# A change to a kernel

A Trainium2 kernel in raw Bass. Each change is traced through the code before it is run; then its result is given, and at the end why.

## The inputs

From the reference program:

~~~python
D_MODEL = 1024
BATCH = 1
SEQ = 256
DEPTH = 2
HEAD_DIM = 64
EPS = 1e-6
N_BRANCH = 3
CONV_WIDTH = D_MODEL
CONV_KERNEL = 31
RET_HEADS = 4
RET_QK_DIM = D_MODEL // RET_HEADS
RET_V_DIM = 2 * RET_QK_DIM
RET_CHUNK = 128
RET_THETA = 10000.0
ATTN_HEADS = D_MODEL // HEAD_DIM
ATTN_KV_HEADS = 4
ATTN_WINDOW = 128
ATTN_BLOCK = 128
ROPE_THETA = 500000.0
ROPE_DIM = HEAD_DIM // 4
IN_SPLITS = (
    2 * CONV_WIDTH,
    CONV_WIDTH,
    RET_HEADS * RET_QK_DIM,
    RET_HEADS * RET_QK_DIM,
    RET_HEADS * RET_V_DIM,
    RET_HEADS * RET_V_DIM,
    ATTN_HEADS * HEAD_DIM,
    ATTN_KV_HEADS * HEAD_DIM,
    ATTN_KV_HEADS * HEAD_DIM,
    ATTN_HEADS * HEAD_DIM,
    N_BRANCH * D_MODEL,
)
IN_WIDTH = sum(IN_SPLITS)
DEPTH_2 = 1
GRID_W = 64
CTX_LEN = 256
MIX_WIDTH = D_MODEL
RWKV_WIDTH = MIX_WIDTH // 2
HEAD_SIZE = 64
RWKV_HEADS = RWKV_WIDTH // HEAD_SIZE
FNET_WIDTH = MIX_WIDTH - RWKV_WIDTH
FNET_GROUPS = 8
FNET_GROUP_W = FNET_WIDTH // FNET_GROUPS
N_DIR = 2
def setup_inputs(seed=0):
    out = dict(first_inputs(seed))
    for name, value in second_inputs(seed + 1).items():
        if name != "x":
            out[name + "_2"] = value
    return out
def setup_inputs(seed=0):
    import zlib
    import numpy as np
    out = dict(_drawn_inputs(seed))
    spreads = {}
    factors = {'conv_b': 4.675,
     'conv_ln_g': 6.711,
     'conv_ln_b': 8.0,
     'q_norm_g': 8.0,
     'k_norm_g': 8.0,
     'attn_sink': 8.0,
     'b_ada_2': 3.519,
     'w2_decay_2': 8.0,
     'a0_2': 3.234,
     'a2_iclr_2': 4.086,
     'r_k_2': 7.064,
     'k_k_2': 4.815,
     'k_a_2': 4.4,
     'gn_g_2': 8.0,
     'gn_b_2': 31.885,
     'b_fno_2': 27.397,
     'b_router_2': 28.086,
     'b1_2': 27.611,
     'b2_2': 8.0,
     'ln2_b_2': 2.806}
    for name, (base, spread) in spreads.items():
        noise = np.random.default_rng([zlib.crc32(name.encode()), seed]).standard_normal(out[name].shape)
        drawn = base * np.exp(spread * noise) if base else spread * noise
        out[name] = __import__('jax').numpy.asarray(drawn.astype(out[name].dtype))
    for name, factor in factors.items():
        out[name] = (out[name] * factor).astype(out[name].dtype)
    return out
~~~

## The kernel

This version passes the check below. Parts that the changes do not touch are left out, as marked.

~~~python
from contextlib import ExitStack
import numpy as np
import concourse.bass as bass
from concourse import mybir
ALU = mybir.AluOpType
ACT = mybir.ActivationFunctionType
F32 = mybir.dt.float32
AX_X = mybir.AxisListType.X
P = 128
D = 1024
DC = D // P
T = 256
TC = T // P
DEPTH = 2
UNIT = 512
RING = 3
EPS = 1e-6
class Signal:
    def __init__(self, ctx, nc, name, per=0, unit=1, base=0):
        self.sem = None if nc is None else ctx.enter_context(nc.semaphore(name))
        self.name, self.per, self.unit, self.base, self.n = name, per, unit, base, 0
    def at(self, turn, n):
        return self.base + n * self.unit + (0 if turn is None else turn * (self.per * self.unit))
    def now(self, turn):
        return self.at(turn, self.n)
    def one(self):
        self.n += 1
        return self.unit
def follow(before, marks, per):
    after = Signal(None, None, before.name, per, before.unit, before.base + marks * before.unit)
    after.sem = before.sem
    return after
CONST = {}
CONST_WIDTH = 0
for _name, _width in (("ones", P), ("ident", P), ("blk64", P), ("perm", P), ("dup", 2 * P), ("cosR", T), ("sinR", T),
                      ("cosA", T), ("sinA", T), ("ahead", TC * T), ("behind", TC * T), ("window", TC * T), ("pick", 2)):
# ... lines 37 to 44 left out
    part = np.arange(P)
# ... lines 46 to 49 left out
    half = ROPE_DIM // 2
# ... lines 51 to 60 left out
    turned = (inside < 2 * half)[:, None]
    put("cosA", np.where(turned, np.cos(ang), 1.0))
    put("sinA", np.where(turned, np.where(inside < half, -1.0, 1.0)[:, None] * np.sin(ang), 0.0))
    first = part[:, None] + P * np.arange(TC)[None, :]
# ... lines 65 to 83 left out
PAR = {}
PAR_WIDTH = 0
for _name, _width in (("norm_g", DC), ("b_gate", 3 * DC), ("conv_b", DC), ("ln_g", DC), ("ln_b", DC),
                      ("dw", DC * TAPS), ("decay", 2 * RET_HEADS), ("qg", 1), ("kg", 1), ("sink", ATTN_HEADS)):
# ... lines 88 to 100 left out
ADA = 6
# ... lines 102 to 130 left out
    def sb(name, shape):
        g[name] = ctx.enter_context(nc.sbuf_tensor(name, [P] + shape, F32))
# ... lines 133 to 142 left out
    sb("par", [PAR_WIDTH])
# ... lines 144 to 152 left out
    sb("rows", [3, T])
# ... lines 154 to 160 left out
    spent = g["r_gate"][:, 0:8, :].rearrange("p (n s c) t -> p n s c t", n=2, s=2)
# ... lines 162 to 165 left out
    ones, blk64 = g["c"]("ones"), g["c"]("blk64")
# ... lines 167 to 180 left out
                mm = nc.tensor.matmul(g["bank"][4][32 * q:32 * q + 32, :, :].rearrange("p a b -> p (a b)"),
                                      g["cond"][:, 2 * q + k, :], w[:, 2 * q + k, :], start=(k == 0), stop=(k == 1))
# ... lines 183 to 188 left out
            mm = nc.tensor.matmul(g["bank"][5][:, 0, 2 * n:2 * n + 2], g["weighed"][:, 0, n // 2, (n % 2) * P:(n % 2 + 1) * P],
                                  g["c"]("pick"), start=True, stop=True)
        mm.then_inc(g["ada_done"].sem, g["ada_done"].one())
    def bank_of(p):
        before = p - PROJ_BANKS
# ... lines 194 to 236 left out
            pe.wait_ge(g["x_squared"].sem, g["x_squared"].at(l, c // 2 + 1))
        mm = nc.tensor.matmul(stat[0], ones, g["b_buf"][:, c, :], start=(c == 0), stop=(c == DC - 1))
    mm.then_inc(g["x_sum"].sem, g["x_sum"].one())
    pe.wait_ge(g["cond_ready"].sem, 1)
    ada(0)
    pe.wait_ge(g["h_ready"].sem, g["h_ready"].at(l, 1))
# ... lines 243 to 251 left out
    pe.wait_ge(g["conv_folded"].sem, g["conv_folded"].at(l, 1))
# ... lines 253 to 257 left out
    pe.wait_ge(g["conv_centred"].sem, g["conv_centred"].at(l, 1))
# ... lines 259 to 265 left out
            pe.wait_ge(g["ret_weighed"].sem, g["ret_weighed"].at(l, h))
# ... lines 267 to 271 left out
        mm.then_inc(g["ret_scores"].sem, g["ret_scores"].one())
    def ret_out(h):
        if h == 0:
            pe.wait_ge(g["ret_mean"].sem, g["ret_mean"].at(l, 1))
        pe.wait_ge(g["ret_weighed"].sem, g["ret_weighed"].at(l, h + 1))
        if h:
            pe.wait_ge(g["ret_o_out"].sem, g["ret_o_out"].at(l, h))
        for v in range(4):
            for j in range(TC):
                mm = nc.tensor.matmul(g["bank"][5 + v // 2][:, v % 2, :],
                                      g["rv"][:, j, h * RET_V + v * P:h * RET_V + (v + 1) * P],
                                      g["weighed"][:, h % 2, j, :], start=(j == 0), stop=(j == TC - 1))
        mm.then_inc(g["ret_o"].sem, g["ret_o"].one())
    def ret_var(h):
        pe.wait_ge(g["ret_centred"].sem, g["ret_centred"].at(l, h + 1))
        sums(stat[1], ones, lambda c: g["b_buf"][:, 4 * (h % 2) + c, :], 2).then_inc(
            g["ret_var"].sem, g["ret_var"].one())
# ... lines 289 to 310 left out
        mm.then_inc(g["qk_sum"].sem, g["qk_sum"].one())
    def qk_swap(n):
        pe.wait_ge(g["qk_normed"].sem, g["qk_normed"].at(l, n + 1))
        if n:
            pe.wait_ge(g["qk_ready"].sem, g["qk_ready"].at(l, n))
        src = g["ak"] if n == 4 else g["aq"][:, 2 * n:2 * n + 2, :]
        for j in range(2):
            mm = nc.tensor.matmul(sc[1][:, j, :], g["c"]("perm"), src[:, j, :], start=True, stop=True)
        mm.then_inc(g["qk_swapped"].sem, g["qk_swapped"].one())
# ... lines 320 to 323 left out
    pe.wait_ge(g["qk_ready"].sem, g["qk_ready"].at(l, 5))
# ... lines 325 to 328 left out
        mm.then_inc(g["k_twice"].sem, g["k_twice"].one())
# ... lines 330 to 333 left out
            pe.wait_ge(g["att_shift"].sem, g["att_shift"].at(l, 2 * c))
# ... lines 335 to 339 left out
        mm.then_inc(g["att_scores"].sem, g["att_scores"].one())
    def att_turn(h):
        pe.wait_ge(g["att_p"].sem, g["att_p"].at(l, h + 1))
        if h:
            pe.wait_ge(g["att_pt"].sem, g["att_pt"].at(l, h))
# ... lines 345 to 348 left out
        mm.then_inc(g["att_turned"].sem, g["att_turned"].one())
    def att_out(c):
        kv = c // 2
        pe.wait_ge(g["att_pt"].sem, g["att_pt"].at(l, 2 * c + 2))
# ... lines 353 to 356 left out
                mm = nc.tensor.matmul(g["bank"][7 if c % 2 else 3][side * 64:side * 64 + 64, 0, :],
                                      g["av"][:, j, kv * 64:kv * 64 + 64], g["probT"][:, side, j, :],
                                      start=(j == 0), stop=(j == TC - 1))
        mm.then_inc(g["att_o"].sem, g["att_o"].one())
# ... lines 361 to 373 left out
        mm = y_pair(Z_PAIRS + i, [Z_UNITS + i // 2], (i % 2) * 2 * P, g["a_buf"])
    def ret_piece(n):
        if n == 0:
            pe.wait_ge(g["ret_y"].sem, g["ret_y"].at(l, 4))
        group, row, side = n // 4, n // 2 % 2, n % 2
# ... lines 379 to 412 left out
        mm = y_pair(Z_PAIRS + 8 + i, [Z_UNITS + 6 + i // 2], (i % 2) * 2 * P, g["ao"])
    pe.wait_ge(g["merged"].sem, g["merged"].at(l, 1))
    for i in range(4):
        mm = y_pair(Z_PAIRS + 12 + i, [Z_UNITS + 8 + i // 2], (i % 2) * 2 * P, g["merged_buf"])
def hybrid_scalar(act, nc, g, l):
    par = g["par"]
    def take(p, out, func):
        act.wait_ge(g["z_done"].sem, g["z_done"].at(l, p + 1))
        nc.scalar.activation(out, g["bank"][p % PROJ_BANKS][:, :, :], func).then_inc(g["z_out"].sem, g["z_out"].one())
# ... lines 422 to 424 left out
            g["x_squared"].sem, g["x_squared"].one())
# ... lines 426 to 430 left out
        nc.scalar.activation(out, ssq, ACT.Sqrt, bias=g["eps"][:, 0:1], scale=1.0 / n).then_inc(
            g[signal].sem, g[signal].one())
    stat, rows = [g["bank"][7][:, 0, :], g["bank"][3][:, 0, :]], g["rows"]
    act.wait_ge(g["x_sum"].sem, g["x_sum"].at(l, 1))
    root(rows[:, 0, :], stat[0], D, "x_root")
    act.wait_ge(g["decay_sum"].sem, g["decay_sum"].at(l, 1))
    nc.scalar.activation(g["decays"][:, :, :], g["decays"][:, :, :], ACT.Exp, scale=-1.0).then_inc(
        g["decay_ready"].sem, g["decay_ready"].one())
# ... lines 439 to 453 left out
    act.wait_ge(g["conv_sum"].sem, g["conv_sum"].at(l, 2))
    root(rows[:, 1, :], stat[1], D, "conv_root")
    act.wait_ge(g["conv_normed"].sem, g["conv_normed"].at(l, 1))
# ... lines 457 to 559 left out
def hybrid_vector(dve, nc, g, l):
# ... lines 561 to 705 left out
    def att_shift(h):
# ... lines 707 to 777 left out
    last = l == DEPTH - 1
# ... lines 779 to 797 left out
def hybrid_loads(sp, nc, g, l):
    for n, (kind, u) in enumerate(SEQUENCE):
# ... lines 800 to 809 left out
        if kind == "ada":
            src = g["w_ada"][:, :, bass.ds(l * (ADA * UNIT) + u * UNIT, UNIT)]
        elif u < Z_UNITS:
            src = g["w_in"][bass.ds(l, 1), :, u * UNIT:(u + 1) * UNIT]
        else:
            name, i = next((x, u - Z_UNITS - a) for x, a, b in OUT_UNITS if a <= u - Z_UNITS < b)
            row, col = (D * (i % 2), UNIT * (i // 2)) if name == "w_ret_out" else (0, UNIT * i)
            src = g[name][bass.ds(l, 1), row:row + D, col:col + UNIT]
# ... lines 818 to 823 left out
DIRS = 2
DN = DIRS * NC
SHIFTED = 16
STEPS = T // C2
# ... lines 828 to 833 left out
LN_EPS, GN_EPS = 1e-5, 64e-5
ALPHA = 2.0 ** 0.25
LOG_W = -float(np.exp(-0.5))
SH1, SC1, GT1, SH2, SC2, GT2 = (DC * i for i in range(6))
# ... lines 838 to 843 left out
def mixer_constants():
# ... lines 845 to 857 left out
    part = np.arange(P)
# ... lines 859 to 866 left out
MIX_PAR = {}
# ... lines 868 to 873 left out
def mixer_parameters(ln0_g, ln0_b, b_ada, mu_shift, w0, a0, r_k, k_k, k_a, gn_g, gn_b, b_fno, ln1_g, ln1_b, ln2_g, ln2_b,
                     c, c_ctx):
    rows = [a.reshape(-1, P).T for a in (ln0_g, ln0_b, b_ada, mu_shift, w0, a0, r_k, k_k, k_a, gn_g, gn_b, b_fno,
# ... lines 877 to 879 left out
def mixer_signals(ctx, nc, g):
    for name, per, *more in (
# ... lines 882 to 891 left out
        ("mo_done", 4), ("mo_out", 4), ("res_squared", 1),
    ):
# ... lines 894 to 899 stand in the diff
        return g[name]
    sb("stack", [DC, 2 * T])
# ... lines 902 to 939 left out
def row(ap, n):
    return ap.unsqueeze(1).to_broadcast([P, n, ap.shape[-1]])
IN_ORDER = (1, 2, 3, 0, 1, 2, 3, 4)
IN_DONE = (4, 8, 10, 14, 18, 22, 26, 30)
def mixer_loads(sp, nc, g):
    for n, u in enumerate(IN_ORDER):
# ... lines 946 to 949 left out
        src = g["w_in2"][0, :, u * UNIT:(u + 1) * UNIT]
# ... lines 951 to 960 left out
def each_turn(g, turns, names):
    counts = [g[name] for name in names]
    for i in range(turns):
        before = [x.n for x in counts]
        yield i
        if i < turns - 1:
            for x, n in zip(counts, before):
                x.n = n
def chunk_start(lat, i, d):
    base = T if lat else 0
# ... lines 971 to 1009 left out
def norm_fold(dve, nc, g, half):
    src = g["xT"][:, :, :] if half else g["stack"][:, :, 0:T]
    fold = g["squares"][:, :, half * T:(half + 1) * T]
# ... lines 1013 to 1017 left out
def norm_centre(dve, nc, g, half):
    src = g["xT"][:, :, :] if half else g["stack"][:, :, 0:T]
# ... lines 1020 to 1025 left out
def norm_fold_squares(dve, nc, g, half):
    fold = g["squares"][:, :, half * T:(half + 1) * T]
# ... lines 1028 to 1033 left out
def norm_scale(dve, nc, g, half):
    mod, mp, side = g["mod"], g["mpar"], 1 - half
    gain, bias = (mp[:, MIX_PAR[name]:MIX_PAR[name] + DC] for name in ("ln0_g", "ln0_b"))
# ... lines 1037 to 1064 left out
def norm_affine(act, nc, g, half):
    cols = slice(half * T, (half + 1) * T)
    src = g["squares"] if half else g["stack"]
    act.wait_ge(g["ln_normed"].sem, g["ln_normed"].at(None, half + 1))
    for c in range(DC):
        ins = nc.scalar.activation(g["stack"][:, c, cols], src[:, c, cols], ACT.Identity,
                                   scale=g["affine"][:, 2 * half, c:c + 1], bias=g["affine"][:, 2 * half + 1, c:c + 1])
    ins.then_inc(g["h_done"].sem, g["h_done"].one())
def mixer_tensor(pe, nc, g):
    ones, blk64 = g["c"]("ones"), g["c"]("blk64")
    flat = [b[:, :, :].rearrange("p a b -> p (a b)") for b in g["bank"]]
    def slot(u):
# ... lines 1077 to 1376 left out
    def par(name, i=0):
        return mp[:, MIX_PAR[name] + i:MIX_PAR[name] + i + 1]
# ... lines 1379 to 1570 left out
def mixer_vector(dve, nc, g):
# ... lines 1572 to 1575 left out
    def par(name, i=0):
        return mp[:, MIX_PAR[name] + i:MIX_PAR[name] + i + 1]
# ... lines 1578 to 1780 left out
    first = g["mc"]("first").rearrange("p (d w) -> p d w", d=DIRS)
# ... lines 1782 to 1808 left out
    def step(turn):
        lat_, i = turn >= STEPS, turn % STEPS
        wide = 2 * C2 if lat_ else C2
        last = turn == 2 * STEPS - 1
# ... lines 1813 to 1891 left out
    for i in range(4):
# ... lines 1893 to 1898 left out
        both = xT[:, 2 * i:2 * i + 2, :]
# ... lines 1900 to 1902 left out
    v.tensor_scalar(g["lnrow"][:, 1, 0:T], g["bank"][0][:, 0, :], 1.0 / D, None, ALU.mult).then_inc(
        g["init_dve"].sem, g["init_dve"].one())
    dve.wait_ge(g["init_dve"].sem, g["init_dve"].now(None))
    v.tensor_tensor(xT[:, :, :], xT[:, :, :], row(g["lnrow"][:, 1, 0:T], DC), ALU.subtract).then_inc(
        g["init_dve"].sem, g["init_dve"].one())
    dve.wait_ge(g["init_dve"].sem, g["init_dve"].now(None))
    v.tensor_tensor(squares[:, :, 0:T], xT[:, :, :], xT[:, :, :], ALU.mult).then_inc(
# ... lines 1910 to 1912 left out
    dve.wait_ge(g["init_dve"].sem, g["init_dve"].now(None))
    v.tensor_tensor(xT[:, :, :], xT[:, :, :], row(g["lnrow"][:, 0, 0:T], DC), ALU.mult).then_inc(
# ... lines 1915 to 1923 stand in the diff
SLOTS = 64
# ... lines 1925 to 1963 stand in the diff
        return g[name]
    more = sb("ring2", [E_UNITS - RING, DC, UNIT])
    g["slots"] = [g["ring"][:, i] for i in range(RING)] + [more[:, i] for i in range(E_UNITS - RING)]
# ... lines 1967 to 1977 stand in the diff
        sb(name, [TC, JOBS])
    sb("top", [TC, 8])
# ... lines 1980 to 1998 left out
    sb("lin", [2, 2 * P])
    sb("sig", [2, 2 * P])
# ... lines 2001 to 2032 stand in the diff
                     (g["wr"][:, :, :], g["w_router"][0].rearrange("(k p) e -> p k e", p=P))):
# ... lines 2034 to 2057 stand in the diff
    nc.tensor.matmul(flat[5][:, 0:N_EXPERTS], tri, m[:, 0, :], start=True, stop=True)
    nc.tensor.matmul(flat[5][:, N_EXPERTS:2 * N_EXPERTS], ones, m[:, 0, :], start=True, stop=False)
    nc.tensor.matmul(flat[5][:, N_EXPERTS:2 * N_EXPERTS], tri, m[:, 1, :], start=False, stop=True)
    for t in range(TC):
        mm = nc.tensor.matmul(flat[5][:, 2 * N_EXPERTS:3 * N_EXPERTS], ones, m[:, t, :], start=(t == 0), stop=(t == 1))
    mm.then_inc(g["ranked"].sem, g["ranked"].one())
    pe.wait_ge(g["gates_set"].sem, g["gates_set"].at(None, 1))
# ... lines 2065 to 2074 stand in the diff
        for t in range(TC):
            for side in range(2):
                mm = nc.tensor.matmul(half(flat[6], side), g["sel"][:, t, :], g["h_tok"][:, t, side * UNIT:(side + 1) * UNIT],
                                      start=(t == 0), stop=(t == 1))
        return mm
    def turn_gathered():
# ... lines 2081 to 2111 stand in the diff
            for k in range(2):
                for b in range(2):
                    for side in range(2):
# ... lines 2115 to 2117 left out
                    if j == 3 and k == 1 and b == 0:
                        mm.then_inc(g["u_first"].sem, g["u_first"].one())
            mm.then_inc(g["e_unit"].sem, g["e_unit"].one())
        pe.wait_ge(g["sel_ready"].sem, g["sel_ready"].at(t, 1))
        gather().then_inc(g["ga_done"].sem, g["ga_done"].one())
        pe.wait_ge(g["ye_out"].sem, g["ye_out"].at(t, 0))
        pe.wait_ge(g["st_out"].sem, g["st_out"].at(t, 0))
# ... lines 2125 to 2129 left out
        pe.wait_ge(g["ga_out"].sem, g["ga_out"].at(t, 1))
        turn_gathered().then_inc(g["gb_done"].sem, g["gb_done"].one())
        pe.wait_ge(g["st_out"].sem, g["st_out"].at(t, 1))
        pe.wait_ge(g["hid_ready"].sem, g["hid_ready"].at(t, 1))
        for c in range(4):
            mm = nc.tensor.transpose(flat[7][:, c * P:(c + 1) * P], g["hid"][:, c::4], ident)
        mm.then_inc(g["ht_done"].sem, g["ht_done"].one())
        pe.wait_ge(g["ht_out"].sem, g["ht_out"].at(t, 1))
        for j in range(2):
            w = landed(4 + j)
            for c in range(4):
                for side in range(2):
                    at = c * D + side * UNIT
# ... lines 2143 to 2165 stand in the diff
            ins = nc.scalar.activation(g["h_tok"][:, t, b * UNIT:(b + 1) * UNIT], flat[2 * t + b], ACT.Copy)
        ins.then_inc(g["turned_out"].sem, g["turned_out"].one())
    act.wait_ge(g["top_set"].sem, g["top_set"].at(None, 1))
    for t in range(TC):
        ins = nc.scalar.activation(g["odds"][:, t, :], g["logit"][:, t, :], ACT.Exp, bias=g["few"][:, t, 0:1])
    ins.then_inc(g["odds_ready"].sem, g["odds_ready"].one())
    act.wait_ge(g["gates_turned"].sem, g["gates_turned"].at(None, 1))
    nc.scalar.activation(g["gT"][:, :], flat[7][0:N_EXPERTS, 0:T], ACT.Copy).then_inc(
        g["gates_out"].sem, g["gates_out"].one())
# ... lines 2175 to 2178 left out
    act.wait_ge(g["ga_done"].sem, g["ga_done"].at(None, 0))
    take_gathered().then_inc(g["ga_out"].sem, 1)
    act.wait_ge(g["gb_done"].sem, g["gb_done"].at(None, 0))
    take_rows().then_inc(g["gt_out"].sem, 1)
# ... lines 2183 to 2188 stand in the diff
            act.wait_ge(g["glu_ready"].sem, g["glu_ready"].at(t, b + 1))
            nc.scalar.activation(g["sig"][:, b, :], g["glu"][:, b, :], ACT.Sigmoid, scale=SIG_ALPHA).then_inc(
                g["sig_ready"].sem, g["sig_ready"].one())
        act.wait_ge(g["ga_done"].sem, g["ga_done"].at(t, 1))
        take_gathered().then_inc(g["ga_out"].sem, g["ga_out"].one())
        act.wait_ge(g["st_done"].sem, g["st_done"].at(t, 1))
        nc.scalar.activation(g["selgT"][:, :], flat[7][:, 0:T], ACT.Copy).then_inc(g["st_out"].sem, g["st_out"].one())
        act.wait_ge(g["gb_done"].sem, g["gb_done"].at(t, 1))
        take_rows().then_inc(g["gt_out"].sem, g["gt_out"].one())
        act.wait_ge(g["ht_done"].sem, g["ht_done"].at(t, 1))
        nc.scalar.activation(g["hidT"][:, :, :, :].rearrange("p c h s -> p (c h s)"), flat[7], ACT.Copy).then_inc(
# ... lines 2200 to 2224 stand in the diff
        ins = v.max(top[:, t, :], logit[:, t, :])
    ins.then_inc(g["e_dve"].sem, g["e_dve"].one())
    dve.wait_ge(g["e_dve"].sem, g["e_dve"].now(None))
    v.tensor_scalar(few[:, :, 0:1], top[:, :, 0:1], -1.0, None, ALU.mult).then_inc(g["top_set"].sem, g["top_set"].one())
# ... lines 2229 to 2328 left out
    turns = moe_turns(dve, g)
    glu, lin = g["glu"], g["lin"]
    with dve.Fori(0, turns) as t:
# ... lines 2332 to 2335 left out
        for b in range(2):
            if b == 0:
                dve.wait_ge(g["u_first"].sem, g["u_first"].at(t, 1))
            else:
                dve.wait_ge(g["e_unit"].sem, g["e_unit"].at(t, 4))
            both = flat[4 + b].rearrange("p (f s) -> p f s", s=2)
            v.tensor_scalar(glu[:, b, :], both[:, :, 0], LIMIT, None, ALU.min).then_inc(
                g["glu_ready"].sem, g["glu_ready"].one())
            v.tensor_scalar(lin[:, b, :], both[:, :, 1], LIMIT, -LIMIT, ALU.min, ALU.max).then_inc(
# ... lines 2345 to 2349 left out
                                   op1=ALU.mult).then_inc(g["moe_step"].sem, g["moe_step"].one())
        dve.wait_ge(g["moe_step"].sem, g["moe_step"].now(t))
        dve.wait_ge(g["sig_ready"].sem, g["sig_ready"].at(t, 2))
# ... lines 2353 to 2388 stand in the diff
def program(nc, w, out):
    with ExitStack() as ctx:
        shared = dict(w)
        shared["hybrid"] = shared["mixer"] = True
        shared["bank"] = [ctx.enter_context(nc.psum_tensor(f"bank{i}", [P, 2, T], F32)) for i in range(8)]
        for name, shape in (("ring", [RING, DC, UNIT]), ("xT", [DC, T]), ("shared_cons", [SHARED_CONST]), ("mod", [6 * DC, 2]),
                            ("mpar", [MIX_PAR_WIDTH]), ("eps3", [1])):
            shared[name] = ctx.enter_context(nc.sbuf_tensor(name, [P] + shape, F32))
        shared["c"] = lambda name: shared["shared_cons"][:, CONST[name][0]:CONST[name][1]]
# ... lines 2398 to 2404 stand in the diff
        hyb["c"] = lambda name: shared["c"](name) if CONST[name][1] <= SHARED_CONST else \
            hyb["cons"][:, CONST[name][0] - SHARED_CONST:CONST[name][1] - SHARED_CONST]
        hybrid_signals(ctx, nc, hyb)
        for name, shape in (("moec", [MOE_CONST_WIDTH]), ("wr", [DC, N_EXPERTS])):
            shared[name] = ctx.enter_context(nc.sbuf_tensor(name, [P] + shape, F32))
        mix = dict(shared)
# ... lines 2411 to 2415 left out
        mix["wf_zero"] = Signal(ctx, nc, "wf_zero", 2)
        mix["landed_b"] = [follow(s, DEPTH * s.per, mixer_units(i)) for i, s in enumerate(hyb["landed"])]
# ... lines 2418 to 2424 stand in the diff
        moe["e_landed"] = [follow(s, s.per, 1) for s in mix["landed_b"]] \
            + [Signal(ctx, nc, f"landed{i}", 1, 16) for i in range(RING, E_UNITS)]
# ... lines 2427 to 2434 left out
        def _(sp):
            sp.dma_start(shared["xT"][:, :, :], shared["x"]).then_inc(start_in.sem, start_in.one())
            sp.dma_start(shared["shared_cons"][:, :], shared["cons_dram"][:, 0:SHARED_CONST]).then_inc(
                start_in.sem, start_in.one())
            sp.dma_start(hyb["cons"][:, :], shared["cons_dram"][:, SHARED_CONST:CONST_WIDTH]).then_inc(start_in.sem, start_in.one())
            sp.dma_start(shared["mpar"][:, :], shared["mpar_dram"]).then_inc(start_in.sem, start_in.one())
            for l in each_turn(hyb, DEPTH, layer_names):
# ... lines 2442 to 2450 stand in the diff
                hybrid_pool(pool, nc, hyb, l)
            mixer_pool(pool, nc, mix, moe)
            moe_pool(pool, nc, moe)
        @block.scalar
        def _(act):
            act.wait_ge(eps_set.sem, 1)
            act.wait_ge(start_in.sem, start_in.at(None, 4))
            nc.scalar.activation(hyb["cond"][:, :, 0:2],
                                 shared["mpar"][:, MIX_PAR["cond"]:MIX_PAR["cond"] + 2 * DC].rearrange(
                                     "p (c s) -> p c s", s=2), ACT.Silu).then_inc(hyb["cond_ready"].sem, 1)
            for l in each_turn(hyb, DEPTH, layer_names):
                hybrid_scalar(act, nc, hyb, l)
            mixer_scalar(act, nc, mix)
            moe_scalar(act, nc, moe)
# ... lines 2465 to 2470 stand in the diff
            for l in each_turn(hyb, DEPTH, layer_names):
                hybrid_vector(dve, nc, hyb, l)
# ... lines 2473 to 2475 left out
        def _(pe):
            pe.sem_inc(hyb["y_done"].sem, hyb["y_done"].base)
# ... lines 2478 to 2513 left out
~~~

## The check

Each version is built for the chip and then run in the instruction-level simulator with its race detector on. The run must end, and the outputs must be finite and agree with the reference within bounds. A version can fail by a data race, a semaphore race, a deadlock, NaN or inf, wrong values, a read of memory that it has not written, or a refusal by the build. The simulator fills memory that was never written with NaN and refuses most reads of bytes that still belong to an earlier tile.

## Change 1, to the kernel above

~~~diff
--- before.py
+++ after.py
@@ -894,6 +894,7 @@
         g[name] = Signal(ctx, nc, name, per, *more)
     g["mix_in"] = Signal(ctx, nc, "mix_dma", 6, 16)
     g["ctx_in"] = Signal(ctx, nc, "ctx_in", 1, 16)
+    g["x_part"] = Signal(ctx, nc, "x_part", DC)
 def mixer_memory(ctx, nc, g):
     def sb(name, shape):
         g[name] = ctx.enter_context(nc.sbuf_tensor(name, [P] + shape, F32))
@@ -1915,9 +1916,10 @@
         g["init_dve"].sem, g["init_dve"].one())
     dve.wait_ge(g["init_dve"].sem, g["init_dve"].now(None))
     for c in range(DC):
-        ins = v.tensor_scalar(xT[:, c, :], xT[:, c, :], par("ln1_g", c), par("ln1_b", c), ALU.mult, ALU.add)
-    ins.then_inc(g["x_mixed"].sem, g["x_mixed"].one())
-    dve.wait_ge(g["x_mixed"].sem, g["x_mixed"].at(None, 1))
+        v.tensor_scalar(xT[:, c, :], xT[:, c, :], par("ln1_g", c), par("ln1_b", c), ALU.mult, ALU.add).then_inc(
+            g["x_part"].sem, g["x_part"].one())
+    dve.wait_ge(g["x_part"].sem, g["x_part"].at(None, DC))
+    dve.sem_inc(g["x_mixed"].sem, g["x_mixed"].one())
 N_EXPERTS = 32
 TOP_K = 4
 D_FF = 1024
@@ -1925,39 +1927,43 @@
 EXTRA = 16
 JOBS = N_EXPERTS + EXTRA
 E_UNITS = 6
+KEPT = 16
 LIMIT, SIG_ALPHA = 7.0, 1.702
 MOE_CONST = {}
 MOE_CONST_WIDTH = 0
-for _name, _width in (("tri", P), ("slot", SLOTS), ("b_router", N_EXPERTS)):
+for _name, _width in (("tri", P), ("slot", SLOTS), ("fold", N_EXPERTS), ("b_router", N_EXPERTS)):
     MOE_CONST[_name] = (MOE_CONST_WIDTH, MOE_CONST_WIDTH + _width)
     MOE_CONST_WIDTH += _width
 GRID = EXTRA * N_EXPERTS
 def moe_constants():
     part = np.arange(P)
-    return np.concatenate([part[:, None] < part[None, :], np.broadcast_to(np.arange(SLOTS), (P, SLOTS))],
-                          axis=1).astype(np.float32)
+    return np.concatenate([part[:, None] < part[None, :], np.broadcast_to(np.arange(SLOTS), (P, SLOTS)),
+                           part[:, None] % N_EXPERTS == np.arange(N_EXPERTS)[None, :]], axis=1).astype(np.float32)
 def moe_grids():
     o, e = np.meshgrid(np.arange(EXTRA), np.arange(N_EXPERTS), indexing="ij")
     grids = np.broadcast_to(np.concatenate([o.reshape(-1), e.reshape(-1)]), (P, 2 * GRID))
     return np.concatenate([grids, np.arange(P)[:, None]], axis=1).astype(np.float32)
 def moe_signals(ctx, nc, g, hyb):
     for name, per, base in (
-        ("h_made", 1, 0), ("turned_out", 2, 0), ("turns_set", 1, 0), ("zeros_set", 1, 0), ("odds_ready", 1, 0),
         ("e_unit", E_UNITS, E_UNITS), ("sel_ready", 1, 1), ("gt_out", 1, 1), ("glu_ready", 2, 0), ("sig_ready", 2, 0),
         ("ye_out", 1, 1), ("moe_step", 4, 0),
-        ("acc_done", 1, 0), ("res_out", 4, 0), ("fin_sum", 2, 0), ("fin_squared", 1, 0), ("fin_root", 1, 0),
-        ("x_done", 1, 0),
     ):
         g[name] = Signal(ctx, nc, name, per, 1, base)
-    for name, spent, base in (
-        ("u_first", "x_sum", 0), ("ga_done", "conv_sum", 1), ("gb_done", "ret_scores", 1), ("st_done", "ret_o", 1),
-        ("ht_done", "ret_var", 0), ("ga_out", "x_root", 1), ("st_out", "conv_root", 1), ("ht_out", "decay_ready", 0),
-        ("bsel_ready", "x_squared", 1), ("selg_ready", "h_ready", 0), ("hid_ready", "decay_sum", 0),
-        ("jobs_set", "conv_centred", 0), ("route_done", "qk_sum", 0), ("turned", "qk_swapped", 0), ("chosen", "qk_normed", 0),
-        ("ranked", "k_twice", 0), ("gates_set", "qk_ready", 0), ("gates_turned", "att_scores", 0), ("gates_out", "att_exp", 0),
-        ("top_set", "att_p", 0),
+    for name, spent, base, per in (
+        ("u_first", "x_sum", 0, 1), ("ga_done", "conv_sum", 1, 1), ("gb_done", "ret_scores", 1, 1), ("st_done", "ret_o", 1, 1),
+        ("ht_done", "ret_var", 0, 1), ("ga_out", "x_root", 1, 1), ("st_out", "conv_root", 1, 1), ("ht_out", "decay_ready", 0, 1),
+        ("bsel_ready", "x_squared", 1, 1), ("selg_ready", "h_ready", 0, 1), ("hid_ready", "decay_sum", 0, 1),
+        ("jobs_set", "conv_centred", 0, 1), ("route_done", "qk_sum", 0, 1), ("tiles_done", "ret_weighed", 0, 1),
+        ("tiles_out", "ret_o_out", 0, 1), ("turned", "qk_swapped", 0, 2), ("chosen", "qk_normed", 0, 1),
+        ("ranked", "k_twice", 0, 1), ("gates_set", "qk_ready", 0, 1), ("gates_turned", "att_scores", 0, 1),
+        ("gates_out", "att_exp", 0, 1), ("top_set", "att_p", 0, 1), ("h_made", "ret_root", 0, 4),
+        ("turned_out", "qk_root", 0, 2), ("turns_set", "lambda_ready", 0, 1), ("zeros_set", "pool_step", 0, 1),
+        ("odds_ready", "att_pt", 0, 1), ("acc_done", "att_o", 0, 2), ("res_out", "ret_centred", 0, DC),
+        ("fin_sum", "att_turned", 0, 2), ("fin_centred", "ret_y", 0, 4), ("fin_squared", "ret_mean", 0, 4),
+        ("fin_root", "conv_normed", 0, 1), ("fin_scaled", "att_shift", 0, DC), ("x_done", "conv_folded", 0, DC),
     ):
-        g[name] = follow(hyb[spent], DEPTH * hyb[spent].per + base, 2 if name == "turned" else 1)
+        g[name] = follow(hyb[spent], DEPTH * hyb[spent].per + base, per)
+    g["extra_in"] = [follow(g["start_in"], g["start_in"].per, 1), Signal(ctx, nc, "extra_in", 1, 16)]
 def moe_memory(ctx, nc, g):
     def sb(name, shape, dt=F32, parts=P):
         g[name] = ctx.enter_context(nc.sbuf_tensor(name, [parts] + shape, dt))
@@ -1967,11 +1973,10 @@
     g["slots"] = [s.rearrange("p a b -> p (a b)") for s in g["slots"]]
     g["ec"] = lambda name: g["moec"][:, MOE_CONST[name][0]:MOE_CONST[name][1]]
     sb("b2", [D], parts=N_EXPERTS)
-    sb("b1", [2 * D_FF])
+    sb("b1", [2 * D_FF], parts=N_EXPERTS)
     sb("grids", [2 * GRID + 1])
     sb("h3", [DC, T])
     sb("h_tok", [TC, D])
-    sb("zero", [2 * T])
     for name in ("logit", "above", "equal", "count", "chosen_map", "odds"):
         sb(name, [TC, N_EXPERTS])
     for name in ("rank", "gate_map"):
@@ -2001,32 +2006,47 @@
     sb("hid", [4 * P])
     sb("hidT", [4, 2, SLOTS])
     sb("ye", [4 * P])
-    sb("fin", [DC, T])
     sb("finrow", [2, T])
+    sb("tiles", [T])
+    extra = sb("extra", [2, DC * UNIT])
+    g["extra"] = {4: extra[:, 0], 5: extra[:, 1]}
+    g["fin"] = g["h3"]
 def moe_turns(eng, g):
     eng.wait_ge(g["turns_set"].sem, 1)
     return eng.value_load(g["turns"][0:1, 0:1], min_val=N_EXPERTS, max_val=JOBS - 1)
 def moe_loads(sp, nc, g):
-    def unit(e, j):
+    def unit(e, j, slot):
         if j < 4:
             rows = g["w1"][0, bass.ds(e, 1), (j // 2) * 4 * P:(j // 2 + 1) * 4 * P, :]
             src = rows.rearrange("o (p c) n -> p (o c) n", c=4)[:, 2 * (j % 2):2 * (j % 2) + 2, :]
-            return sp.dma_start(g["slots"][j].rearrange("p (c n) -> p c n", c=2), src)
+            return sp.dma_start(slot.rearrange("p (c n) -> p c n", c=2), src)
         rows = g["w2"][0, bass.ds(e, 1), (j - 4) * 4 * P:(j - 3) * 4 * P, :]
-        return sp.dma_start(g["slots"][j].rearrange("p (c n) -> p c n", c=4), rows.rearrange("o (p c) n -> p (o c) n", c=4))
-    for j in (1, 2, 0, 3, 4, 5):
-        if g["mixer"] and j == 2:
+        return sp.dma_start(slot.rearrange("p (c n) -> p c n", c=4), rows.rearrange("o (p c) n -> p (o c) n", c=4))
+    def landed(j):
+        return g["e_landed"][j]
+    for j in (1, 2, 0):
+        if j == 2:
             sp.wait_ge(g["mo_done"].sem, g["mo_done"].at(None, 4))
-        if g["mixer"] and j == 3:
-            sp.wait_ge(g["x_mixed"].sem, g["x_mixed"].at(None, 1))
-        unit(0, j).then_inc(g["e_landed"][j].sem, g["e_landed"][j].unit)
+        unit(0, j, g["slots"][j]).then_inc(landed(j).sem, landed(j).unit)
+    sp.wait_ge(g["x_mixed"].sem, g["x_mixed"].at(None, 1))
+    for dst, what in (("grids", g["grids_dram"]), ("b2", g["b2_dram"][0]), ("b1", g["b1_dram"][0])):
+        sp.dma_start(g[dst][:, :], what).then_inc(g["late_in"].sem, g["late_in"].one())
+    for j in (3, 4, 5):
+        unit(0, j, g["slots"][j]).then_inc(landed(j).sem, landed(j).unit)
+    for j, s in zip((4, 5), g["extra_in"]):
+        unit(KEPT, j, g["extra"][j]).then_inc(s.sem, s.one())
     turns = moe_turns(sp, g)
     sp.wait_ge(g["jobs_set"].sem, g["jobs_set"].at(None, 1))
-    with sp.Fori(1, turns) as t:
-        e = sp.value_load(g["jobs"][0:1, bass.ds(t, 1)], min_val=0, max_val=N_EXPERTS - 1)
-        for j in range(E_UNITS):
+    def job(t, units):
+        e = KEPT if type(t) is int else sp.value_load(g["jobs"][0:1, bass.ds(t, 1)], min_val=0, max_val=N_EXPERTS - 1)
+        for j in units:
             sp.wait_ge(g["e_unit"].sem, t * E_UNITS + (j + 1))
-            unit(e, j).then_inc(g["e_landed"][j].sem, g["e_landed"][j].one())
+            unit(e, j, g["slots"][j]).then_inc(landed(j).sem, landed(j).unit)
+    with sp.Fori(1, KEPT) as t:
+        job(t, range(E_UNITS))
+    job(KEPT, range(4))
+    with sp.Fori(KEPT + 1, turns) as t:
+        job(t, range(E_UNITS))
 def moe_early_loads(pool, nc, g):
     a = MOE_CONST["b_router"][0]
     for dst, src in ((g["moec"][:, 0:a], g["moe_const_dram"]), (g["moec"][:, a:], g["moe_par_dram"]),
@@ -2034,24 +2054,32 @@
         pool.dma_start(dst, src).then_inc(g["moe_in"].sem, g["moe_in"].one())
 def moe_pool(pool, nc, g):
     pool.wait_ge(g["x_mixed"].sem, g["x_mixed"].at(None, 1))
-    pool.dma_start(g["grids"][:, :], g["grids_dram"]).then_inc(g["late_in"].sem, g["late_in"].one())
-    pool.dma_start(g["b2"][:, :], g["b2_dram"][0]).then_inc(g["late_in"].sem, g["late_in"].one())
-    pool.wait_ge(g["zeros_set"].sem, g["zeros_set"].at(None, 1))
-    pool.dma_start(g["b1"][0:N_EXPERTS, :], g["b1_dram"][0]).then_inc(g["late_in"].sem, g["late_in"].one())
+    nc.gpsimd.memset(g["ye"][:, :], 0.0)
+    nc.gpsimd.memset(g["selgT"][:, :], 0.0).then_inc(g["zeros_set"].sem, g["zeros_set"].one())
+MOE_LOOP = ("e_unit", "u_first", "ga_done", "st_done", "gb_done", "ht_done")
 def moe_tensor(pe, nc, g):
     flat = [b[:, :, :].rearrange("p a b -> p (a b)") for b in g["bank"]]
     ident, ones, tri = g["c"]("ident"), g["c"]("ones"), g["ec"]("tri")
     pe.wait_ge(g["moe_in"].sem, g["moe_in"].at(None, 3))
-    pe.wait_ge(g["h_made"].sem, g["h_made"].at(None, 1))
-    for t in range(TC):
-        for k in range(DC):
-            mm = nc.tensor.matmul(flat[4][:, t * N_EXPERTS:(t + 1) * N_EXPERTS], g["h3"][:, k, t * P:(t + 1) * P],
-                                  g["wr"][:, k, :], start=(k == 0), stop=(k == DC - 1))
-    mm.then_inc(g["route_done"].sem, g["route_done"].one())
+    for k in range(DC):
+        q = k // 2
+        if k % 2 == 0:
+            pe.wait_ge(g["h_made"].sem, g["h_made"].at(None, q + 1))
+        mm = nc.tensor.matmul(flat[4][32 * q:32 * q + 32, 0:T], g["wr"][:, k, :], g["h3"][:, k, :],
+                              start=(k % 2 == 0), stop=(k % 2 == 1))
+    mm.then_inc(g["tiles_done"].sem, g["tiles_done"].one())
+    def sum_tiles():
+        pe.wait_ge(g["tiles_out"].sem, g["tiles_out"].at(None, 1))
+        for t in range(TC):
+            mm = nc.tensor.matmul(flat[6][:, t * N_EXPERTS:(t + 1) * N_EXPERTS], g["tiles"][:, t * P:(t + 1) * P],
+                                  g["ec"]("fold"), start=True, stop=True)
+        mm.then_inc(g["route_done"].sem, g["route_done"].one())
     for t in range(TC):
         for k in range(DC):
             mm = nc.tensor.transpose(flat[2 * t + k // 4][:, (k % 4) * P:(k % 4 + 1) * P],
                                      g["h3"][:, k, t * P:(t + 1) * P], ident)
+            if t == 0 and k == 1:
+                sum_tiles()
         mm.then_inc(g["turned"].sem, g["turned"].one())
     pe.wait_ge(g["chosen"].sem, g["chosen"].at(None, 1))
     m = g["chosen_map"]
@@ -2065,10 +2093,14 @@
     for t in range(TC):
         mm = nc.tensor.transpose(flat[7][0:N_EXPERTS, t * P:(t + 1) * P], g["gate_map"][:, t, 0:N_EXPERTS], ident)
     mm.then_inc(g["gates_turned"].sem, g["gates_turned"].one())
-    pe.wait_ge(g["turned_out"].sem, g["turned_out"].at(None, 2))
-    pe.wait_ge(g["zeros_set"].sem, g["zeros_set"].at(None, 1))
-    for b in range(4):
-        nc.tensor.matmul(flat[b], g["zero"][:, 0:P], g["zero"][:, :], start=True, stop=False, skip_group_check=True)
+    def start_sums(first):
+        if first == 0:
+            pe.wait_ge(g["turned_out"].sem, g["turned_out"].at(None, 2))
+            pe.wait_ge(g["gates_out"].sem, g["gates_out"].at(None, 1))
+            pe.wait_ge(g["late_in"].sem, g["late_in"].at(None, 3))
+        for n in range(first, first + 4):
+            nc.tensor.matmul(g["bank"][n // 2][:, n % 2, :], g["b2"][:, n * P:(n + 1) * P], g["gT"][:, :],
+                             start=(n % 2 == 0), stop=False, skip_group_check=True)
     def half(bank, side):
         return bank[side * SLOTS:(side + 1) * SLOTS, :]
     def gather():
@@ -2081,31 +2113,37 @@
         for c in range(4):
             mm = nc.tensor.transpose(flat[6][:, c * P:(c + 1) * P], g["gsel"][:, c::4], ident)
         return mm
-    def scatter():
+    def scatter(last=False):
         for n in range(4):
             for side in range(2):
                 b, at = 2 * side + n // 2, n % 2
-                nc.tensor.matmul(g["bank"][b][:, at, :], half(g["ye"], side)[:, n * P:(n + 1) * P], half(g["selgT"], side),
-                                 start=False, stop=False, skip_group_check=True)
+                mm = nc.tensor.matmul(g["bank"][b][:, at, :], half(g["ye"], side)[:, n * P:(n + 1) * P], half(g["selgT"], side),
+                                      start=False, stop=last, skip_group_check=True)
+            if last and n % 2 == 1:
+                mm.then_inc(g["acc_done"].sem, g["acc_done"].one())
     pe.wait_ge(g["sel_ready"].sem, g["sel_ready"].at(None, 0))
     gather().then_inc(g["ga_done"].sem, 1)
+    start_sums(0)
     pe.wait_ge(g["ga_out"].sem, g["ga_out"].at(None, 0))
     turn_gathered().then_inc(g["gb_done"].sem, 1)
-    pe.wait_ge(g["gates_out"].sem, g["gates_out"].at(None, 1))
-    pe.wait_ge(g["late_in"].sem, g["late_in"].at(None, 3))
+    start_sums(4)
     turns = moe_turns(pe, g)
     pe.sem_inc(g["e_unit"].sem, E_UNITS)
     pe.sem_inc(g["st_done"].sem, 1)
-    with pe.Fori(0, turns) as t:
+    def job(t, kept=0):
         def landed(j):
+            if type(t) is int and j in g["extra"]:
+                s = g["extra_in"][j - 4]
+                pe.wait_ge(s.sem, s.at(None, 1))
+                return g["extra"][j]
             s = g["e_landed"][j]
-            pe.wait_ge(s.sem, s.at(t, 1))
+            pe.wait_ge(s.sem, s.at(t, 0 if kept and j in g["extra"] else 1))
             return g["slots"][j]
         pe.wait_ge(g["bsel_ready"].sem, g["bsel_ready"].at(t, 0))
         for b in range(2):
             for side in range(2):
                 at = (2 * side + b) * UNIT
-                nc.tensor.matmul(half(flat[4 + b], side), g["bsel"][:, :], g["b1"][:, at:at + UNIT], start=True, stop=False)
+                nc.tensor.matmul(half(flat[4 + b], side), g["bsel"][0:N_EXPERTS, :], g["b1"][:, at:at + UNIT], start=True, stop=False)
         pe.wait_ge(g["gt_out"].sem, g["gt_out"].at(t, 0))
         for j in range(4):
             w = landed(j)
@@ -2143,23 +2181,38 @@
                     mm = nc.tensor.matmul(half(flat[7], side), g["hidT"][:, c, j, :], w[:, at:at + UNIT],
                                           start=(j == 0 and c == 0), stop=(j == 1 and c == 3))
             mm.then_inc(g["e_unit"].sem, g["e_unit"].one())
+    for part in each_turn(g, 3, MOE_LOOP):
+        if part == 0:
+            with pe.Fori(0, KEPT) as t:
+                job(t)
+        elif part == 1:
+            job(KEPT)
+        else:
+            with pe.Fori(KEPT + 1, turns) as t:
+                job(t, 1)
     pe.wait_ge(g["all_out"].sem, 1)
-    scatter()
-    pe.wait_ge(g["late_in"].sem, g["late_in"].at(None, 3))
-    for n in range(DC):
-        mm = nc.tensor.matmul(g["bank"][n // 2][:, n % 2, :], g["b2"][:, n * P:(n + 1) * P], g["gT"][:, :],
-                              start=False, stop=True, skip_group_check=True)
-    mm.then_inc(g["acc_done"].sem, g["acc_done"].one())
-    pe.wait_ge(g["res_out"].sem, g["res_out"].at(None, 4))
+    scatter(True)
+    for n, c in enumerate(END_ORDER):
+        pe.wait_ge(g["res_out"].sem, g["res_out"].at(None, n + 1))
+        mm = nc.tensor.matmul(g["bank"][4][:, 0, :], ones, g["xT"][:, c, :], start=(n == 0), stop=(n == DC - 1))
+    mm.then_inc(g["fin_sum"].sem, g["fin_sum"].one())
     for c in range(DC):
-        mm = nc.tensor.matmul(g["bank"][4][:, 0, :], ones, g["xT"][:, c, :], start=(c == 0), stop=(c == DC - 1))
-    mm.then_inc(g["fin_sum"].sem, g["fin_sum"].one())
-    pe.wait_ge(g["fin_squared"].sem, g["fin_squared"].at(None, 1))
-    for c in range(DC):
+        if c % 2 == 0:
+            pe.wait_ge(g["fin_squared"].sem, g["fin_squared"].at(None, c // 2 + 1))
         mm = nc.tensor.matmul(g["bank"][5][:, 0, :], ones, g["fin"][:, c, :], start=(c == 0), stop=(c == DC - 1))
     mm.then_inc(g["fin_sum"].sem, g["fin_sum"].one())
+END_ORDER = (0, 1, 4, 5, 2, 3, 6, 7)
 def moe_scalar(act, nc, g):
     flat = [b[:, :, :].rearrange("p a b -> p (a b)") for b in g["bank"]]
+    for c in range(DC):
+        act.wait_ge(g["x_part"].sem, g["x_part"].at(None, c + 1))
+        ins = nc.scalar.activation(g["h3"][:, c, :], g["xT"][:, c, :], ACT.Identity, scale=g["mod"][:, SC2 + c, 0:1],
+                                   bias=g["mod"][:, SH2 + c, 0:1])
+        if c % 2:
+            ins.then_inc(g["h_made"].sem, g["h_made"].one())
+    act.wait_ge(g["tiles_done"].sem, g["tiles_done"].at(None, 1))
+    nc.scalar.activation(g["tiles"][:, :], flat[4][:, 0:T], ACT.Copy).then_inc(g["tiles_out"].sem, g["tiles_out"].one())
+    nc.scalar.activation(g["finrow"][0:1, 0, 0:1], g["eps3"][0:1, 0:1], ACT.Exp)
     for t in range(TC):
         act.wait_ge(g["turned"].sem, g["turned"].at(None, t + 1))
         for b in range(2):
@@ -2183,6 +2236,7 @@
     act.wait_ge(g["zeros_set"].sem, g["zeros_set"].at(None, 1))
     act.sem_inc(g["ye_out"].sem, 1)
     act.sem_inc(g["st_out"].sem, 1)
+    nc.scalar.activation(g["xT"][:, :, :], g["xT"][:, :, :], ACT.Copy, scale=ALPHA)
     turns = moe_turns(act, g)
     with act.Fori(0, turns) as t:
         for b in range(2):
@@ -2200,25 +2254,28 @@
             g["ht_out"].sem, g["ht_out"].one())
         act.wait_ge(g["e_unit"].sem, g["e_unit"].at(t, 6))
         nc.scalar.activation(g["ye"][:, :], flat[7], ACT.Copy).then_inc(g["ye_out"].sem, g["ye_out"].one())
-    nc.scalar.activation(g["finrow"][0:1, 0, 0:1], g["zero"][0:1, 0:1], ACT.Copy).then_inc(g["all_out"].sem, 1)
+    nc.scalar.activation(g["finrow"][0:1, 0, 0:1], g["eps3"][0:1, 0:1], ACT.Copy).then_inc(g["all_out"].sem, 1)
+    nc.scalar.activation(g["finrow"][0:1, 1, 0:1], g["eps3"][0:1, 0:1], ACT.Sqrt)
+    for i in range(4):
+        act.wait_ge(g["fin_centred"].sem, g["fin_centred"].at(None, i + 1))
+        nc.scalar.activation(g["fin"][:, 2 * i:2 * i + 2, :], g["xT"][:, 2 * i:2 * i + 2, :], ACT.Square).then_inc(
+            g["fin_squared"].sem, g["fin_squared"].one())
     act.wait_ge(g["fin_sum"].sem, g["fin_sum"].at(None, 2))
     nc.scalar.activation(g["finrow"][:, 0, :], g["bank"][5][:, 0, :], ACT.Sqrt, bias=g["eps3"][:, 0:1], scale=1.0 / D).then_inc(
         g["fin_root"].sem, g["fin_root"].one())
+    for c in range(DC):
+        act.wait_ge(g["fin_scaled"].sem, g["fin_scaled"].at(None, c + 1))
+        b = MIX_PAR["ln2_b"] + c
+        nc.scalar.activation(g["xT"][:, c, :], g["xT"][:, c, :], ACT.Identity, bias=g["mpar"][:, b:b + 1]).then_inc(
+            g["x_done"].sem, g["x_done"].one())
 def moe_vector(dve, nc, g):
     v = nc.vector
     flat = [b[:, :, :].rearrange("p a b -> p (a b)") for b in g["bank"]]
     mp, mod, xT = g["mpar"], g["mod"], g["xT"]
-    for name in ("zero", "ye", "selgT", "b1"):
-        v.memset(g[name][:, :], 0.0)
-    ins = v.memset(g["eps3"][:, :], LN_EPS)
-    ins.then_inc(g["zeros_set"].sem, g["zeros_set"].one())
-    for c in range(DC):
-        ins = v.tensor_scalar(g["h3"][:, c, :], xT[:, c, :], mod[:, SC2 + c, 0:1], mod[:, SH2 + c, 0:1], ALU.mult, ALU.add)
-    ins.then_inc(g["h_made"].sem, g["h_made"].one())
     logit, top, few = g["logit"], g["top"], g["few"]
     dve.wait_ge(g["moe_in"].sem, g["moe_in"].at(None, 3))
     dve.wait_ge(g["route_done"].sem, g["route_done"].at(None, 1))
-    v.tensor_tensor(logit[:, :, :], flat[4][:, 0:TC * N_EXPERTS].rearrange("p (t e) -> p t e", t=TC),
+    v.tensor_tensor(logit[:, :, :], flat[6][:, 0:TC * N_EXPERTS].rearrange("p (t e) -> p t e", t=TC),
                     row(g["ec"]("b_router"), TC), ALU.add).then_inc(g["e_dve"].sem, g["e_dve"].one())
     dve.wait_ge(g["e_dve"].sem, g["e_dve"].now(None))
     for t in range(TC):
@@ -2353,36 +2410,23 @@
         v.tensor_tensor(g["hid"][:, :].rearrange("p (b f) -> p b f", b=2), lin[:, :, :], g["sig"][:, :, :], ALU.mult).then_inc(
             g["hid_ready"].sem, g["hid_ready"].one())
         choose_bias(t + 1).then_inc(g["bsel_ready"].sem, g["bsel_ready"].one())
-    dve.wait_ge(g["acc_done"].sem, g["acc_done"].at(None, 1))
-    fin = g["fin"]
+    for n, c in enumerate(END_ORDER):
+        dve.wait_ge(g["acc_done"].sem, g["acc_done"].at(None, n // 4 + 1))
+        v.scalar_tensor_tensor(out=xT[:, c, :], in0=g["bank"][c // 2][:, c % 2, :], scalar=mod[:, GT2 + c, 0:1], in1=xT[:, c, :],
+                               op0=ALU.mult, op1=ALU.add).then_inc(g["res_out"].sem, g["res_out"].one())
+    dve.wait_ge(g["res_out"].sem, g["res_out"].at(None, DC))
+    dve.wait_ge(g["fin_sum"].sem, g["fin_sum"].at(None, 1))
     for i in range(4):
-        for j in range(2):
-            c = 2 * i + j
-            ins = v.tensor_scalar(fin[:, c, :], g["bank"][i][:, j, :], mod[:, GT2 + c, 0:1], None, ALU.mult)
-        ins.then_inc(g["e_dve"].sem, g["e_dve"].one())
-        dve.wait_ge(g["e_dve"].sem, g["e_dve"].now(None))
         both = xT[:, 2 * i:2 * i + 2, :]
-        v.scalar_tensor_tensor(out=both, in0=both, scalar=ALPHA, in1=fin[:, 2 * i:2 * i + 2, :], op0=ALU.mult,
-                               op1=ALU.add).then_inc(g["res_out"].sem, g["res_out"].one())
-    dve.wait_ge(g["fin_sum"].sem, g["fin_sum"].at(None, 1))
-    v.tensor_scalar(g["finrow"][:, 1, :], g["bank"][4][:, 0, :], 1.0 / D, None, ALU.mult).then_inc(
-        g["e_dve"].sem, g["e_dve"].one())
-    dve.wait_ge(g["e_dve"].sem, g["e_dve"].now(None))
-    v.tensor_tensor(xT[:, :, :], xT[:, :, :], row(g["finrow"][:, 1, :], DC), ALU.subtract).then_inc(
-        g["e_dve"].sem, g["e_dve"].one())
-    dve.wait_ge(g["e_dve"].sem, g["e_dve"].now(None))
-    v.tensor_tensor(fin[:, :, :], xT[:, :, :], xT[:, :, :], ALU.mult).then_inc(
-        g["fin_squared"].sem, g["fin_squared"].one())
+        v.scalar_tensor_tensor(out=both, in0=row(g["bank"][4][:, 0, :], 2), scalar=-1.0 / D, in1=both, op0=ALU.mult,
+                               op1=ALU.add).then_inc(g["fin_centred"].sem, g["fin_centred"].one())
     dve.wait_ge(g["fin_root"].sem, g["fin_root"].at(None, 1))
     v.reciprocal(g["finrow"][:, 0, :], g["finrow"][:, 0, :]).then_inc(g["e_dve"].sem, g["e_dve"].one())
     dve.wait_ge(g["e_dve"].sem, g["e_dve"].now(None))
-    v.tensor_tensor(xT[:, :, :], xT[:, :, :], row(g["finrow"][:, 0, :], DC), ALU.mult).then_inc(
-        g["e_dve"].sem, g["e_dve"].one())
-    dve.wait_ge(g["e_dve"].sem, g["e_dve"].now(None))
     for c in range(DC):
-        a, b = MIX_PAR["ln2_g"] + c, MIX_PAR["ln2_b"] + c
-        ins = v.tensor_scalar(xT[:, c, :], xT[:, c, :], mp[:, a:a + 1], mp[:, b:b + 1], ALU.mult, ALU.add)
-    ins.then_inc(g["x_done"].sem, g["x_done"].one())
+        a = MIX_PAR["ln2_g"] + c
+        v.scalar_tensor_tensor(out=xT[:, c, :], in0=xT[:, c, :], scalar=mp[:, a:a + 1], in1=g["finrow"][:, 0, :],
+                               op0=ALU.mult, op1=ALU.mult).then_inc(g["fin_scaled"].sem, g["fin_scaled"].one())
 INIT_DVE = 45
 def mixer_units(i):
     return len(range(i, B_UNITS, RING))
@@ -2398,7 +2442,7 @@
         shared["x_mixed"] = Signal(ctx, nc, "x_mixed", 1)
         start_in = Signal(ctx, nc, "start_in", 4, 16)
         eps_set = Signal(ctx, nc, "eps_set", 1)
-        out_done = Signal(ctx, nc, "out_done", 1, 16)
+        out_done = Signal(ctx, nc, "out_done", 4, 16)
         hyb = dict(shared)
         with ExitStack() as scope:
             hybrid_memory(scope, nc, hyb)
@@ -2418,7 +2462,8 @@
         mix["norm_step"] = follow(hyb["conv_silu"], DEPTH * hyb["conv_silu"].per, 10)
         mix["init_dve"] = follow(hyb["dve_step"], DEPTH * hyb["dve_step"].per, INIT_DVE)
         moe = dict(shared)
-        moe["mo_done"] = mix["mo_done"]
+        moe["mo_done"], moe["x_part"] = mix["mo_done"], mix["x_part"]
+        moe["start_in"] = start_in
         with ExitStack() as scope:
             moe_memory(scope, nc, moe)
         moe_signals(ctx, nc, moe, hyb)
@@ -2442,9 +2487,10 @@
                 hybrid_loads(sp, nc, hyb, l)
             mixer_loads(sp, nc, mix)
             moe_loads(sp, nc, moe)
-            sp.wait_ge(moe["x_done"].sem, 1)
-            sp.dma_start(out, shared["xT"][:, :, :]).then_inc(out_done.sem, out_done.one())
-            sp.wait_ge(out_done.sem, out_done.at(None, 1))
+            for i in range(4):
+                sp.wait_ge(moe["x_done"].sem, moe["x_done"].at(None, 2 * i + 2))
+                sp.dma_start(out[:, 2 * i:2 * i + 2, :], shared["xT"][:, 2 * i:2 * i + 2, :]).then_inc(out_done.sem, out_done.one())
+            sp.wait_ge(out_done.sem, out_done.at(None, 4))
         @block.gpsimd
         def _(pool):
             for l in each_turn(hyb, DEPTH, layer_names):
@@ -2465,6 +2511,7 @@
         @block.vector
         def _(dve):
             nc.vector.memset(hyb["cond"][:, :, :], 0.0)
+            nc.vector.memset(shared["eps3"][:, :], LN_EPS)
             nc.vector.memset(hyb["eps"][:, :], EPS).then_inc(eps_set.sem, eps_set.one())
             dve.sem_inc(hyb["y_out"].sem, hyb["y_out"].base)
             dve.wait_ge(start_in.sem, start_in.at(None, 4))
~~~

### Trace

1. Hunks in order.
 - Signals: `x_part` is added. The ln1 loop increments it per chunk, then `dve.sem_inc` raises `x_mixed`.
 - MoE constants gain `fold` (32 columns), and `KEPT = 16`.
 - `moe_signals`: many signals, `turns_set` among them, move from own semaphores to `follow(hyb[...])`. `extra_in` is new.
 - Memory: `zero` and `fin` go; `tiles` and `extra` come; `fin` becomes `h3`; `b1` is declared on 32 partitions.
 - Loads: the late constants move to SP, and the job loop splits at 16.
 - Pool: memsets of `ye` and `selgT`.
 - PE: routing by column tiles in bank 4, a fold matmul in bank 6, bias matmuls that start banks 0 to 3, split job loops, a marked last scatter.
 - ACT makes `h3`, scales `xT`, squares, and adds the final bias. DVE's tail is rewritten. The output leaves in four DMAs.
 - `eps3` is set at the start.

2. `x_part`. Eight increments, then `dve.wait_ge(... at(None, DC))` for 8, then `sem_inc` of `x_mixed`. The wait is on completed instructions, so the sequencer increment cannot run ahead of the data. ACT reads chunk c at `x_part` c+1: 1 for the first, 5 for c=4, 8 for the last. Ordered.

3. Routing. For k=0..7, q=k//2, the output is `flat[4][32*q:32*q+32, 0:T]`, with M=32 and N=256 fp32, 1 KiB of a 2 KiB bank. The starts are 0, 32, 64 and 96. The question is whether the `start` of q=1 clears q=0's bits. The Trainium skill's PSUM page puts the cleared region at bank × quadrants written, so the four groups are independent. ACT copies all 128 written partitions into `tiles` after `tiles_done`. The matmul with `fold` sums rows 32q+e into expert e, giving [128 tokens, 32] per t in bank 6. DVE now reads `flat[6]`, after `route_done`. `fold` occupies columns 192 to 223, `b_router` starts at 224, and the host array is 128+64+32=224 wide. It closes.

4. `sum_tiles()` sits after k=1 of t=0 and waits for `tiles_out`. ACT's copy needs only `tiles_done`, which PE issued before. ACT waits for `turned` only after that copy. No cycle.

5. Bias start. `start_sums(0)` handles n=0..3 (banks 0 and 1), and `start_sums(4)` handles n=4..7. `start=(n % 2 == 0)` clears the bank; the odd n finds its bits clear and overwrites its half. The scatters then add. `gates_out`, `turned_out` and `late_in` 3 are waited first. `late_in` counts three SP DMAs, all waited in full. Ordered.

6. Jobs. SP first loads units 0 to 5 for job 0, plus `extra` 4 and 5 for expert 16. Loops cover t=1..15, then job 16 loads units 0 to 3 only, then t=17 onwards. PE at t=16 uses `extra` for j=4 and 5. For t≥17, slots 4 and 5 have had one load fewer, so `at(t, 0)` is right: t=17 has 17 loads (t=0..15 and 17). For `e_unit`, PE adds 6 first, so SP's wait `t*6+j+1` means unit j of job t-1 is finished. It holds at t=1 (7 for j=0), and at t=17 (103: 6+16*6+1, unit 0 of job 16). The counts agree. That expert 16 is job 16 depends on the job list, whose lines are left out.

7. Turn count. The old list had `("turns_set", 1, 0)`, an own semaphore from 0. The new one has `("turns_set", "lambda_ready", 0, 1)`, built by `follow(hyb[spent], DEPTH * hyb[spent].per + base, per)`. The signal object now carries the offset left by the hybrid layers. The question is whether every waiter uses that offset. `moe_turns` is unchanged context:
 `eng.wait_ge(g["turns_set"].sem, 1)`
 It uses the literal 1, not `at(None, 1)`. With `lambda_ready` marked once per layer, the semaphore stands at 2 after two layers and the real mark is 3. Even a single earlier increment meets the literal 1. The lines that increment `lambda_ready` are left out, but a spent hybrid signal must have been incremented. The wait therefore holds nothing back.

8. Consequence on SP. Its order is: wait for `x_mixed`, issue the three late DMAs, units 3, 4 and 5 and the two extras, then `turns = moe_turns(sp, g)`. DMA issue does not wait for the data to land. The next SP instruction is `eng.value_load(g["turns"][0:1, 0:1], min_val=N_EXPERTS, max_val=JOBS - 1)`. The wait for `jobs_set` comes only after this load, so it does not cover it. At `x_mixed`, PE and ACT are still in routing. The turn count depends on expert counts, which need `route_done`, the top-4 choice, `chosen` and `ranked`; all are several cross-engine steps later. So SP reads `turns` before its first write, from bytes never written or left by an earlier scope's tensor.

9. Other callers. PE calls `moe_turns` after `sel_ready` 0 and `ga_out` 0, ACT after the gathered copies. These may be late enough by other waits, but the decisive job lines are left out. SP has no such cover.

10. `zeros_set` and the other renamed signals. Their printed waits use `at(None, ...)` and carry the offset. `x_done` loses its literal 1 in the output hunk and becomes `at(None, 2 * i + 2)`. Only `turns_set` keeps a bare number.

11. ALPHA scaling. `nc.scalar.activation(g["xT"]..., ACT.Copy, scale=ALPHA)` has no increment. DVE reads `xT` after `acc_done`, which follows `all_out`, incremented by a later ACT instruction. The skill calls ACT strict FIFO, so the order holds.

12. Tail. Residual order 0,1,4,5 uses banks 0 and 2, the first marked scatter pair; 2,3,6,7 uses banks 1 and 3. PE sums `xT` chunks per `res_out`. Centring waits for `fin_sum` 1 and reads one PSUM input. ACT's squares into `h3` follow PE's transposes by far. `fin_root` follows all squares, so scaling `xT` is safe. Output waits of 2, 4, 6 and 8 match the chunk counts.

13. Space. `extra` adds 32 KiB and `tiles` 1 KiB; `zero` and `fin` free 2 and 8 KiB, a net +23 KiB. The total cannot be formed, because several tensors are left out.

14. Ranking. The fault of steps 7 and 8 is met on any realistic schedule: SP loads `turns` long before it is written. The same pair is also unordered with DVE's later write, so a race report is the rival. The read comes first in time, and its bytes hold no value of this tensor. Build refusal on space is a lesser risk. The forecast is a read of unwritten memory.

Verdict before the run: it reads memory that it has not written, or goes out of bounds (chance of passing: 5 in 100).

### Result

The version read memory that it had not written, or went out of bounds.

~~~text
RuntimeError: Attempt to read data for sbuf tensor turns (id: 83) accessed memory that's potentially conflicting with
  - m_v (line 900, 
~~~

## Trying a fix

Steps 7 and 8 found this fault: the refused read of `turns` (id 83) is likely SP's `value_load` in `moe_turns`, let through by the literal 1, and the conflicting `m_v` is likely an earlier scope's tensor. The message is cut at line 900.

~~~diff
--- before.py
+++ after.py
@@ -2013,5 +2013,5 @@
     g["fin"] = g["h3"]
 def moe_turns(eng, g):
-    eng.wait_ge(g["turns_set"].sem, 1)
+    eng.wait_ge(g["turns_set"].sem, g["turns_set"].at(None, 1))
     return eng.value_load(g["turns"][0:1, 0:1], min_val=N_EXPERTS, max_val=JOBS - 1)
 def moe_loads(sp, nc, g):
~~~

The wait now asks for the base left by the hybrid layers plus one, which only the MoE mark can supply, so each `value_load` follows the write of `turns`. Too few marks of `lambda_ready` could deadlock it, but its `per` already serves the layers. The run stopped before the job loops, so a fault in the split loops or in the new tail may still be hidden; their printed counts close. Chance of passing: 84 in 100.

The patched version passed the check.

The pass confirms the wait as the cause: with it alone changed, the read of `turns` is accepted and nothing hidden behind it shows in the simulator (the patched version was not run on a chip). The patch cures the fault. It gives up no part of the change; the helper's single wait serves all its callers. That `per` of `lambda_ready` matches its real marks was a guess at left-out lines, which the pass supports.

## Why change 1 failed

The rule comes from the code: `at` returns `self.base + n * self.unit` when no turn is given, and a bare number omits the base. On a followed semaphore, increments of earlier phases can meet such a number. Before the change the same literal was right, because `turns_set` had its own semaphore, which started at 0.

A chip would be exposed too (not run): the same wait can pass early, and a stale word can then become the bound of SP's job loop.

The trace in hindsight. Steps 7 and 8 decided it, and the ranking of the failure kinds in step 14 held. Two points in step 7 rested on left-out lines: that `lambda_ready` is marked once per layer, hence the values 2 and 3, and where it is incremented. The failing run bears out only that at least 1 had arrived. Recounts hold: 6 + 16*6 + 1 = 103, 17 loads of slots 4 and 5 at t=17, and 32 + 1 - 2 - 8 = +23 KiB for the tensors named. The patched version differs from the failing one only in this wait, so the space doubt of step 13 closes for the build, and what steps 2 to 6, 11 and 12 describe shows no fault in the simulator. Step 9's guess about PE and ACT stays open for the failing version.

To carry over. When a signal moves from its own semaphore to one that earlier phases have already raised, find every wait on it, in shared helpers outside the changed lines too, and check that each threshold includes the new base.
